# A change to a kernel

A Trainium2 kernel in raw Bass. Each change is traced through the code before it is run; then its result is given, and at the end why.

## The inputs

From the reference program:

~~~python
D_MODEL = 2048
BATCH = 1
SEQ = 256
DEPTH = 1
POOL_WIDTH = 1024
POOL_GROUPS = 4
POOL_WINDOWS = (2, 4, 8, 16)
POOL_GROUP_DIM = POOL_WIDTH // POOL_GROUPS
CONF_WIDTH = 1024
CONF_KERNEL = 31
SCONV_WIDTH = 1024
SCONV_KERNEL = 3
N_BRANCH = 3
OFF_POOL = POOL_WIDTH
OFF_CONF = OFF_POOL + 2 * CONF_WIDTH
OFF_SCONV = OFF_CONF + 3 * SCONV_WIDTH
D_IN = OFF_SCONV + N_BRANCH * D_MODEL
D_FF = 5504
FFN_KERNEL = 3
EPS = 1e-6
DEPTH_2 = 2
GRID_W = 64
CTX_LEN = 256
HD = 64
H_A = 8
D_A = H_A * HD
H_B = 12
HKV_B = 4
D_B = H_B * HD
KV_B = HKV_B * HD
H_C = 6
NOPE_C = 128
ROPE_DIM = 64
QK_C = NOPE_C + ROPE_DIM
V_C = 128
D_C = H_C * V_C
Q_LORA = 768
KV_LORA = 512
D_MIX = D_A + D_B + D_C
N_IN = 3 * D_A + D_B + 2 * KV_B + Q_LORA + KV_LORA + ROPE_DIM + D_MIX
NA_ROWS = 8
NA_COLS = 16
SW_WINDOW = 128
SW_BLOCK = 128
Q_BLOCK = 128
ROPE_BASE = 10000.0
ADA_SCALE = 0.5
NEG_INF = -1e30
_drawn_inputs = setup_inputs
def setup_inputs(seed=0):
    out = dict(first_inputs(seed))
    for name, value in second_inputs(seed + 1).items():
        if name != "x":
            out[name + "_2"] = value
    return out
def setup_inputs(seed=0):
    import zlib
    import numpy as np
    out = dict(_drawn_inputs(seed))
    spreads = {}
    factors = {'gate_b': 8.0,
     'pool_scale': 2.673,
     'conf_conv_b': 4.894,
     'conf_ln_g': 3.374,
     'conf_ln_b': 8.0,
     'ctx_2': 3.242,
     'norm_w_2': 8.0,
     'b_ada_2': 8.0,
     'qn_a_2': 8.0,
     'kn_a_2': 8.0,
     'rpb_a_2': 8.0,
     'qn_b_2': 8.0,
     'kn_b_2': 8.0,
     'sink_b_2': 8.0,
     'qa_norm_2': 8.0,
     'kva_norm_2': 8.0,
     'w_qb_2': 4.386,
     'qn_c_2': 8.0,
     'kn_c_2': 8.0}
    for name, (base, spread) in spreads.items():
        noise = np.random.default_rng([zlib.crc32(name.encode()), seed]).standard_normal(out[name].shape)
        drawn = base * np.exp(spread * noise) if base else spread * noise
        out[name] = __import__('jax').numpy.asarray(drawn.astype(out[name].dtype))
    for name, factor in factors.items():
        out[name] = (out[name] * factor).astype(out[name].dtype)
    return out
~~~

## The kernel

This version passes the check below. Parts that the changes do not touch are left out, as marked.

~~~python
from contextlib import ExitStack
import numpy as np
import concourse.bass as bass
from concourse import mybir
F32 = mybir.dt.float32
F32R = mybir.dt.float32r
ALU = mybir.AluOpType
ACT = mybir.ActivationFunctionType
AX_X = mybir.AxisListType.X
P = 128
D = 2048
S = 256
KD = D // P
EPS = 1e-6
SLOTS = 8
HI_SLOTS = 4
QW = 8 * P
# ... lines 18 to 22 left out
AHEAD = 3
# ... lines 24 to 38 left out
HD = 64
H_A, H_B, HKV_B, H_C = 8, 12, 4, 6
QK_C = 192
# ... lines 42 to 47 left out
NEG = -1e30
B_ORDER = [3 * (2 * t + a) + i for t in range(2) for i in range(3) for a in range(2)]
# ... lines 50 to 56 stand in the diff
    out = [dict(pre=[], mods=[], rows=[], fold=[], add=[]) for _ in range(n)]
    for t, (nq, m) in list(enumerate(zip(quarters, mods), 0)):
# ... lines 59 to 76 left out
FFN_WEAVE = [weave([2] * 2 * FF_GROUP + [1] * KD, m, lags=(0, 3, 4)) for m in MOD_GROUPS]
REST_WEAVE = weave([2] * 2 * FF_REST + [1] * KD, [0] * (2 * FF_REST + KD))
Z_SPLIT = [(2, 6, 8), (4, 5, 7)]
Z_BEFORE = 0
# ... lines 81 to 87 stand in the diff
    ROWS0[_name] = _n
    _n += sum(_m)
# ... lines 90 to 94 left out
FFN_BLOCK = [sum(map(sum, MOD_GROUPS[:g])) // 8 for g in range(FF_GROUPS)]
# ... lines 96 to 108 left out
assert 8 * len(BLOCKS) == sum(map(sum, MOD_GROUPS)) and sum(MOD_OUT) == 2 * KD and not Z_BEFORE
def row_mods(name):
    return sum(ROW_MODS.get(name, ()))
# ... lines 112 to 114 left out
for _l in range(LAYERS):
    _n = Z_SPLIT[_l]
    PHASES += [(f"z{_l}", 2 * _n[0] + Z_MODS[_l], _n[0]), (f"a{_l}", 24 + row_mods(f"a{_l}"), 12), (f"za{_l}", 2 * _n[1] + row_mods(f"za{_l}"), _n[1]),
               (f"b{_l}", 20 + row_mods(f"b{_l}"), 10), (f"zb{_l}", 2 * _n[2] + row_mods(f"zb{_l}"), _n[2]), (f"c{_l}", 22 + (2 * len(C1_ROWS) if _l else row_mods("c0")), 11), (f"kvb{_l}", 12, 12),
               (f"qb{_l}", 9, 9), (f"out{_l}", 32 + (0 if _l else sum(MOD_OUT)), 16)]
# ... lines 120 to 126 left out
    banks, free, last = [], [], {}
# ... lines 128 to 155 left out
    return of
SQ = _converted()
# ... lines 158 to 163 stand in the diff
          ("conf_w", KB * CONF_K), ("conf_b", KB), ("ln_g", KB), ("ln_b", KB), ("sconv_w", KB * SCONV_K),
          ("ffn_w", FF_CH * 2 * FF_K), ("final_g", KD), ("norm_w", LAYERS * KD), ("b_ada", LAYERS * 3 * KD), ("cvec", KD * 2),
# ... lines 166 to 185 left out
STAGES.insert(STAGES.index("out0"), "gains1")
# ... lines 187 to 200 left out
def build(nc, stream, xT, ctxT, params, consts, natten, out):
# ... lines 202 to 212 left out
    region("raw", SLOTS * QW * 4)
    region("whi", HI_SLOTS * QW * 4)
# ... lines 215 to 225 left out
    raw = sb("raw", [SLOTS, QW], F32, "raw")
    wlo = sb("wlo", [SLOTS, QW], F32R, "raw")
    whi = sb("whi", [HI_SLOTS, QW], F32R, "whi")
# ... lines 229 to 293 left out
    def cv(name, a=0, b=None):
        n = dict(CONSTS)[name]
        return con[:, CO[name] + a:CO[name] + (n if b is None else b)]
    with ExitStack() as ctx:
        psum = ctx.enter_context(nc.psum_tensor("psum", [P, 8, 512], F32))
        def sem(name):
            return ctx.enter_context(nc.semaphore(name))
# ... lines 301 to 306 stand in the diff
        gain_in = sem("gain_in")
# ... lines 308 to 414 left out
        def job(name, srcs, n, width, scale=(), cat=(), after=None, roped=False, eps=EPS, at_=None, pairs=None):
            nonlocal src_no, cat_no, pair_no
            jobs.append(dict(name=name, srcs=srcs, n=n, width=width, scale=scale, cat=cat, after=after,
# ... lines 418 to 425 left out
        def split_no(j):
            return sum(jobs[i]["name"] in SPLIT for i in range(j))
        JOBS_OF = {}
# ... lines 429 to 457 left out
        LORA_ADDS = {"ckv": (0, 3), "cq": (3, 5)}
# ... lines 459 to 461 left out
        def layer_jobs(l):
# ... lines 463 to 465 left out
            def heads(base, count, pname, width, roped):
                for k in range(count):
                    ap = qkv[:, base + k, 0:width]
                    job(pname, [(ap, halves, 0, P)], HD, width, scale=[(ap, pv(pname, l), 0, P)], roped=roped)
# ... lines 470 to 480 left out
            def latent_q():
                nonlocal src_no, cat_no
                latents_q.append(dict(src0=src_no, cat0=cat_no, width=chunks_w(l)))
# ... lines 484 to 509 left out
        def projections(name, l):
            w = chunks_w(l)
            tiles_, items = [], {}
# ... lines 513 to 534 left out
            else:
                for t in range(11):
                    tiles_.append((Q0[f"c{l}"] + (C1_WEAVE if l else ROW_WEAVE["c0"])[t]["pos"], 2, 8, hcat, 0, 2 * S if t < 5 else w, qkv, t + 6 if t < 5 else t - 5))
# ... lines 538 to 546 left out
                at_(5, "sum", ckv, 0, 1)
# ... lines 548 to 552 left out
                at_(k0 + 1, "rope", ROPES_OF[f"kpe{l}"][0])
# ... lines 554 to 564 left out
                for t in range(3):
                    late_ = int(t < 2)
                    for n, part in enumerate(("rope", 0, 1)):
                        at_(q0_ + 3 * t + n + 1, "csq", 3 + t, part)
                    at_(q0_ + 3 * t + 1, "rope", ROPES_OF[f"qc{l}"][t])
                    at_(q0_ + 3 * t + 4 + late_, "col", 3 + t, "heads")
                    at_(q0_ + 3 * t + 4 + late_, "qfin", t)
            order = ("sum", "kpe", "fin", "rope", "vt", "kfin", "cat", "lat", "col", "spread", "qfin", "sq", "part", "csq", "sqlo")
            for u in items:
                items[u].sort(key=lambda it: order.index(it[0]))
            steps = max(len(tiles_), max(items) + 1)
            return tiles_, [items.get(u, []) for u in range(steps)]
# ... lines 577 to 586 left out
        tiles_of_c = [projections("c", l)[0] for l in range(LAYERS)]
# ... lines 588 to 591 left out
        def pair_of(l, kind, c, qt):
            q0 = P * qt
# ... lines 594 to 596 left out
            u = dict(no=len(pairs), kind=kind, c=c, nk=nk, nt=nt, k0=k0, q0=q0, bias=None, swa=None, sink=None,
                     scale=(QK_C if kind == "c" else HD) ** -0.5)
            halves_ = [slice(HD * a, HD * a + HD) for a in range(2)]
            def queries(ap):
                return [ap[:, q0 + P * t:q0 + P * t + P] for t in range(nt)]
            if kind == "a":
                u.update(qk=[[(queries(qkv[r, c, :]), qkv[r, 4 + c, k0:k0 + nk]) for r in halves_]], v=[P * c, P * c + HD],
                         nv=HD, y=X[:, c, q0:q0 + P * nt])
# ... lines 605 to 607 left out
            elif kind == "b":
                t = c // 3
                u.update(qk=[[(queries(qkv[r, c, :]), qkv[r, 6 + t, k0:k0 + nk]) for r in halves_]], v=[P * t, P * t + HD],
                         nv=HD, y=X[:, 4 + c, q0:q0 + P * nt], sink=H_B * l + B_ORDER[2 * c])
# ... lines 612 to 614 left out
            else:
                u.update(qk=[[(queries(cqk[:, 2 * c + a, :]), cqk[:, KN + 2 * c + a, k0:k0 + nk]) for a in range(2)],
                             [(queries(cqk[r, QROPE + c, :]), cqk[r, KR + c, k0:k0 + nk]) for r in halves_]],
                         v=[P * (2 * c), P * (2 * c + 1)], nv=P, y=X[:, 10 + 2 * c:12 + 2 * c, q0:q0 + P * nt])
# ... lines 619 to 626 left out
        def column(name, no):
            n = 2 * pairs[no]["nt"]
            a = 8 * ("max", "minus", "total", "factor", "sink").index(name) + 4 * (no % 2)
# ... lines 630 to 636 left out
        def beside(kind, l):
            n, slots = len(PAIRS_OF[f"{kind}{l}"]), 4 * Z_SPLIT[l]["ab".index(kind) + 1]
# ... lines 639 to 641 left out
            z0 = sum(Z_SPLIT[l][:"ab".index(kind) + 1])
            for s, p in at.items():
# ... lines 644 to 657 left out
        def _(sp):
# ... lines 659 to 661 left out
            def first(n):
                sp.wait_ge(weights_used, n + 1)
                sp.dma_start(raw[:, n, :], stream[n]).then_inc(raw_in[n], 16)
# ... lines 665 to 680 left out
            def load(n0, i):
                for k in range(SLOTS):
                    n = n0 + SLOTS * i + k
                    sp.wait_ge(weights_used, n + 1)
                    src = stream[n] if isinstance(n, int) else \
                        stream[bass.ds(n, 1)].rearrange("a p c -> p (a c)")
                    sp.dma_start(raw[:, k, :], src).then_inc(raw_in[k], 16)
            n = SLOTS
            while n < NQ:
                turns = 0
                while n % SLOTS == 0 and n + SLOTS * (turns + 1) <= NQ and \
                        not any(n + SLOTS * turns + k in CHUNKS for k in range(SLOTS)):
                    turns += 1
                if turns:
                    repeat(sp, turns, lambda i: load(n, i))
                    n += SLOTS * turns
                else:
                    sp.wait_ge(weights_used, n + 1)
                    w = used(n, 0)
                    sp.dma_start(raw[:, n % SLOTS, 0:w], stream[n][:, 0:w]).then_inc(raw_in[n % SLOTS], 16)
# ... lines 701 to 707 left out
        def _(act):
            def hi(c, d=0):
                if isinstance(d, int) and c + d >= NC:
                    return
                s = SQ[c]
                slot = s % SLOTS
# ... lines 714 to 720 stand in the diff
                        hi(C0[name] + k + AHEAD, step * i)
                repeat(act, nq // step, body, peel)
            def squares(j, a, b):
                J = jobs[j]
                if J["name"] in SPLIT:
# ... lines 726 to 729 left out
                    act.activation(sq_hi[:, i + 1, 0:J["width"]], sq[:, i, 0:J["width"]], ACT.Copy).then_inc(sq_split, 1)
# ... lines 731 to 738 left out
            def lora_square(l, name, m):
                a0, _ = LORA_ADDS[name]
# ... lines 741 to 745 left out
                a = a0 + m - 1
# ... lines 747 to 753 left out
            def cat_hi_part(J, m):
# ... lines 755 to 757 left out
                for a, b, _, shift in parts:
                    if shift is None:
                        last = act.activation(cat[:, k, a:b], tmp[:, n % 2, a:b], ACT.Copy)
# ... lines 761 to 771 left out
            def piece(n, nb, cat, k, c0):
                act.wait_ge(piece_ready, n + nb + 1)
                act.activation(pick(cat, k, c0, c0 + S), tmp[:, n % 2, 0:S], ACT.Copy).then_inc(piece_hi, 1)
            def of_tile(func, dst, bank, s, d, no, nb, bias=0.0, width=S, scale=1.0, c0=0, done=sig_ready):
                act.wait_ge(weights_used, s + d + SLOTS + 1)
                act.wait_ge(sig_used, no + nb + 1)
                act.activation(dst[:, no % 2, 0:width], psum[:, bank, c0:c0 + width], func, bias=bias,
                               scale=scale).then_inc(done, 1)
            def square(no, ring, d, srcs, scales):
                for m, (ap, scale) in enumerate(zip(srcs, scales)):
                    last = act.activation(rsq[:, ring, S * m:S * m + S], ap(), ACT.Square, scale=scale)
                last.then_inc(rsq_ready, 1)
            def pair(j, m):
# ... lines 785 to 788 left out
                for i in range(2):
                    k = 2 * m + i
                    act.activation(hfull[:, n % 2, i, :], scaled[:, n % 2, i, :], ACT.Identity,
                                   scale=gain[:, k, c:c + 1], bias=ada_t[:, c, 48 * l + k:48 * l + k + 1])
                act.drain()
                act.activation(hcat[:, 2 * m:2 * m + 2, S * c:S * c + S], hfull[:, n % 2, :, :],
                               ACT.Copy).then_inc(h_hi, 1)
# ... lines 796 to 798 left out
            for i in range(X_PIECES):
                n = KD // X_PIECES
                act.wait_ge(x_in[i], 16)
                for k in range(n * i, n * i + n):
                    act.activation(hcat[:, k, S:2 * S], X[:, k, 0:S], ACT.Identity,
                                   scale=pv("norm1_g", k)).then_inc(xg_hi, 1)
# ... lines 805 to 820 left out
            act.activation(halves_r[:, :], halves, ACT.Copy).then_inc(halves_in, 1)
            def conf(i):
                for k in range(8):
                    if not (isinstance(i, int) and k + AHEAD < FRONT):
                        hi(C0["conf"] + k + AHEAD, 8 * i)
                    if k % 2 == 1:
                        act.wait_ge(h1_tmp, 4 * i + (k // 2 + 1))
                        act.activation(pick(hcat, 4 * i + k // 2, 0, S), tmp[:, k // 2 % 2, 0:S],
                                       ACT.Copy).then_inc(h1_hi, 1)
# ... lines 830 to 837 left out
            for k in range(16):
                hi(C0["pool"] + k + AHEAD)
                if k % 2 == 1:
                    t = k // 2
                    act.wait_ge(weights_used, Q0["pool"] + k + SLOTS + 1)
                    if t >= 2:
                        act.wait_ge(piece_ready, PIECE["pooled"] + t - 1)
                    act.activation(pool_input(t)[:, PADW:], psum[:, (T0["pool"] + t) % BANKS, 0:S],
                                   ACT.Copy).then_inc(pool_copied, 1)
# ... lines 847 to 849 left out
            def sconv(i):
                for k in range(24):
                    s, d = Q0["sconv"] + k, 24 * i
                    hi(C0["sconv"] + k + AHEAD, d)
# ... lines 854 to 857 left out
                    if k % 6 == 1:
                        of_tile(ACT.Copy, sig, bank, s, d, SIG["sconv"] + c, 4 * i, c0=S)
                    elif k % 2 == 1:
                        n = 2 * (4 * i + c) + (k % 6 == 5)
                        act.wait_ge(weights_used, s + d + SLOTS + 1)
                        if n >= 2:
                            act.wait_ge(sconv_added, n - 1)
                        act.activation(tmp[:, n % 2, S:2 * S], psum[:, bank, S:2 * S], ACT.Copy).then_inc(sconv_right, 1)
# ... lines 866 to 869 left out
            for k in range(2):
                hi(C0["mix"] + k + AHEAD)
                act.wait_ge(weights_used, Q0["mix"] + k + SLOTS + 1)
                for m in range(4):
                    t = 4 * k + m
                    act.activation(hcat[:, KB + t, S:2 * S], psum[:, BANK[T0["mix"] + t], 0:S], ACT.Identity,
                                   scale=pv("pool_scale", t)).then_inc(mixed_hi, 1)
            def branch(name, r):
                def body(i):
                    for k in range(24):
                        s, d = Q0[name] + k, 24 * i
                        hi(C0[name] + k + AHEAD, d)
# ... lines 882 to 885 left out
                        if k % 3 == 2:
# ... lines 887 to 889 left out
                            if name != "br_c":
                                act.wait_ge(weights_used, s + d + SLOTS + 1)
                                act.wait_ge(branch_added, SIG[name] - SIG["br_a"] + t + 8 * i)
                                act.activation(tmp[:, 0, S:2 * S], psum[:, (T0[name] + 2 * t + 1) % BANKS, S:2 * S],
                                               ACT.Copy).then_inc(branch_right, 1)
# ... lines 895 to 905 left out
            def ln_at(t):
# ... lines 907 to 918 left out
                elif t in (12, 13):
                    for k in four:
                        act.wait_ge(ln_ready, KB + k + 1)
                        act.activation(thirdcat[:, k, 0:S], conv[:, k, :], ACT.Copy).then_inc(ln_act, 1)
# ... lines 923 to 925 left out
            def y_hi(l, g):
# ... lines 927 to 931 left out
                act.activation(hcat[:, at:at + b - a, 0:chunks_w(l)], X[:, a:b, 0:chunks_w(l)], ACT.Copy).then_inc(ycat_hi, 1)
# ... lines 933 to 937 left out
            def wo(i):
                for k in range(8):
                    hi(C0["wo"] + k + AHEAD, 8 * i)
                    if k % 2 == 1:
# ... lines 942 to 944 left out
                        act.activation(pick(hcat, 4 * i + t, 0, S), pick(X, 4 * i + t, 0, S), ACT.Identity,
                                       scale=pv("norm2_g", 4 * i + t)).then_inc(norm2_hi, 1)
                        square(RS["wo"] + t, t % 2, d, [lambda: pick(X, 4 * i + t, 0, S)], [1.0])
            repeat(act, 4, wo)
            def ffn(weave_, c0, cb, n, g=0, at_=None, wide=None):
                for t, e in enumerate(weave_):
                    if wide is not None and 0 < t <= 2 * n:
                        ts = T0["ffn"] + 32 * wide + t - 1
                        act.wait_ge(weights_used, SQ[c0 + weave_[t - 1]["cpos"] + 1] + SLOTS + 1)
                        act.wait_ge(psum_free, BANKS + ts - 1)
                        act.activation(tmp[:, (t - 1) % 2, S:2 * S], psum[:, BANK[ts], S:2 * S], ACT.Copy).then_inc(up_right, 1)
# ... lines 956 to 993 left out
            def norm_extra(t):
                k = t - 2
                if 0 <= k < KD:
                    act.wait_ge(h2_tmp, k + 1)
                    act.activation(hcat[:, k, S:2 * S], h2_stage(k), ACT.Copy).then_inc(h2_hi, 1)
# ... lines 999 to 1003 left out
            def projected(name, l):
                tiles_, items = projections(name, l)
                first = T0[f"{name}{l}"]
                for u, (s, nq) in enumerate(t[0:2] for t in tiles_):
                    hi(SQ.index(s) + AHEAD)
# ... lines 1009 to 1011 left out
                    for_heads(items[u], first, l)
                    if nq == 2:
                        hi(SQ.index(s) + 1 + AHEAD)
                    if name == "c" and u in VC_TILES:
                        if u == VC_TILES[0]:
                            act.wait_ge(psum_free, copied(first, u - 1))
                        act.wait_ge(weights_used, s + SLOTS + 1)
                        act.activation(qkv[:, tiles_[u][7], :], psum[:, BANK[first + u], :], ACT.Copy).then_inc(psum_free, 1)
                if name == "a":
                    for n, t in enumerate(value_order(l)):
                        if n < 3:
                            act.wait_ge(values_made, 3 * l + n + 1)
                        else:
                            act.wait_ge(weights_used, tiles_[11][0] + 1 + SLOTS + 1)
                        act.activation(vtok[:, t, 0:4 * P], psum[:, BANK[first + V_TILES[t]], :],
                                       ACT.Copy).then_inc(psum_free, 1)
                        act.drain().then_inc(vt_used, 1)
                return items[len(tiles_):]
            def for_heads(todo, first, l):
                for it in sorted(todo, key=lambda it: it[0] not in ("sq", "part", "csq")):
# ... lines 1032 to 1037 left out
                    elif it[0] == "vt":
                        n = it[1]
                        act.wait_ge(vt_ready, turned(n) + 1)
                        act.activation(vtok[:, :, vts[n][1]:vts[n][1] + P],
                                       psum[:, 7, :].rearrange("p (t c) -> p t c", t=4),
                                       ACT.Copy).then_inc(vt_used, 1)
# ... lines 1044 to 1051 left out
                    elif it[0] == "lat":
                        L, m = latents_q[l], it[1]
                        act.wait_ge(psum_free, copied(first, 10))
                        act.activation(hcat[:, 10 + m, 0:L["width"]], qkv[:, m, 0:L["width"]], ACT.Identity,
                                       scale=pv("qa_norm", 6 * l + m)).then_inc(cat_hi, 1)
            def head_squares(l, p, part, first):
# ... lines 1058 to 1063 left out
                elif part == "rope":
                    tile_ = 23 + 3 * (p - 3)
                    act.wait_ge(weights_used, tiles_of_c[l][tile_][0] + SLOTS + 1)
# ... lines 1067 to 1080 left out
            def probabilities(no):
                u = pairs[no]
                nk, nt, qt = u["nk"], u["nt"], u["q0"] // P
# ... lines 1084 to 1087 left out
                for h in range(2):
                    for t in range(nt):
# ... lines 1090 to 1092 left out
                        scale = u["scale"]
                        if u["kind"] == "c":
                            scale = q_factor[:, 2 * u["c"] + h, qt + t:qt + t + 1]
                        last = act.activation(probs[:, no % 2, h, nk * t:nk * t + nk],
                                              psum[:, s_bank(no) + h, nk * t:nk * t + nk], ACT.Exp, bias=minus[:, i:i + 1],
                                              scale=scale, accum_out=total[:, i:i + 1])
                last.then_inc(exp_ready, 1)
            def transposed(no):
# ... lines 1101 to 1103 left out
                act.activation(probsT[:, :, :], psum[:, T_BANK:T_BANK + 2, :], ACT.Copy).then_inc(pt_ready, 1)
            def gate(l, z):
                name, t = Z_TILE[l][z]
                of_tile(ACT.Tanh, tmp, BANK[T0[name] + t], SQ[C0[name] + 2 * t + 1], 0, SIG[f"z{l}"] + z, 0,
                        width=chunks_w(l), scale=0.5)
            def z_beside(kind, l, carry):
                name, us = f"z{kind}{l}", PAIRS_OF[f"{kind}{l}"]
                at = beside(kind, l)
                z0 = sum(Z_SPLIT[l][:"ab".index(kind) + 1])
                n = Z_SPLIT[l]["ab".index(kind) + 1]
                for s in range(4 * n):
# ... lines 1115 to 1117 left out
                    if s % 2 == 0:
                        hi(C0[name] + s // 2 + AHEAD)
# ... lines 1120 to 1126 left out
            for l in range(LAYERS):
                w = chunks_w(l)
                if l == 0:
                    hi(C0["z0"] + AHEAD)
# ... lines 1131 to 1167 left out
                for t, e in enumerate(OUT_WEAVE):
                    for k in range(2 if t < KD - 1 else 1):
                        hi(C0["out0"] + 2 * t + k + AHEAD)
# ... lines 1171 to 1177 left out
        def _(vec):
            def fence():
                vec.drain()
            def stage(name):
# ... lines 1182 to 1187 stand in the diff
                vec.wait_ge(hi_ready, c + (d if dc is None else dc) + 1)
                n = used(s, d)
                vec.tensor_tensor(wlo[:, slot, 0:n], raw[:, slot, 0:n], whi[:, c % HI_SLOTS, 0:n].bitcast(F32),
                                  ALU.subtract).then_inc(lo_ready, 1)
            def tile_done(s, d):
                vec.wait_ge(weights_used, s + d + SLOTS + 1)
            def axpy(dst, src, scalar):
                return vec.scalar_tensor_tensor(dst, src, scalar, dst, ALU.mult, ALU.add)
            def deviation(j, between=None):
# ... lines 1197 to 1209 left out
                for ap, weight, p0, p1 in J["scale"]:
# ... lines 1211 to 1285 left out
            def conf(i):
                for k in range(8):
# ... lines 1288 to 1306 left out
                    if not (isinstance(i, int) and k + AHEAD < FRONT):
                        lo(C0["conf"] + k + AHEAD, d)
# ... lines 1309 to 1332 left out
            for k in range(16):
                lo(C0["pool"] + k + AHEAD)
# ... lines 1335 to 1355 left out
            def sconv(i):
                for k in range(24):
                    s, d = Q0["sconv"] + k, 24 * i
                    lo(C0["sconv"] + k + AHEAD, d)
# ... lines 1360 to 1651 left out
            def gate0_products(name, e, out):
                for pos, a in e["mods"]:
# ... lines 1654 to 1656 left out
                    vec.wait_ge(raw_in[s % SLOTS], 16 * (s // SLOTS + 1))
# ... lines 1658 to 1664 left out
            def gate1_products(e):
                for pos, a in e["mods"]:
# ... lines 1667 to 1669 left out
                    vec.wait_ge(raw_in[s % SLOTS], 16 * (s // SLOTS + 1))
# ... lines 1671 to 1681 left out
            def projected(name, l):
                tiles_, items = projections(name, l)
# ... lines 1684 to 1713 left out
            def for_heads(todo, l):
                lows = [it[1] for it in todo if it[0] == "sqlo"]
# ... lines 1716 to 1756 left out
            def maxima(no):
# ... lines 1758 to 1765 left out
                    vec.scalar_tensor_tensor(ps[:, :, 0:S], bias[:, n % BIASES, :, :], 1.0 / u["scale"], ps[:, :, 0:S],
                                             ALU.mult, ALU.add)
# ... lines 1768 to 1779 left out
                elif u["sink"] is None:
                    vec.tensor_scalar(negmax, top_, -u["scale"], None, ALU.mult).then_inc(max_ready, 1)
                else:
                    sink = sinks[:, u["sink"]:u["sink"] + 4:3].unsqueeze(2).to_broadcast([P, 2, nt])
                    vec.scalar_tensor_tensor(negmax, top_, -u["scale"], sink, ALU.mult, ALU.min).then_inc(max_ready, 1)
# ... lines 1785 to 1813 left out
            def z_beside(kind, l, carry):
                name, us = f"z{kind}{l}", PAIRS_OF[f"{kind}{l}"]
                at = beside(kind, l)
                z0 = sum(Z_SPLIT[l][:"ab".index(kind) + 1])
                n = Z_SPLIT[l]["ab".index(kind) + 1]
                pending = None
                for s in range(4 * n):
# ... lines 1821 to 1825 left out
                    if s % 2 == 0:
                        pending = C0[name] + s // 2 + AHEAD
# ... lines 1828 to 1843 left out
            for l in range(LAYERS):
                w = chunks_w(l)
                if l == 0:
                    lo(C0["z0"] + AHEAD)
# ... lines 1848 to 1877 left out
                for p in range(n + 3):
                    if p < n:
                        maxima(us[p])
                    if p == 0:
                        lo(C0[f"out{l}"] - 1 + AHEAD)
# ... lines 1883 to 1913 left out
                def row_products(e):
                    for pos, a in e["mods"]:
                        s, (j, n, half_) = Q0["out0"] + pos, OUT_ROWS[a]
                        vec.wait_ge(raw_in[s % SLOTS], 16 * (s // SLOTS + 1))
                        for c in range(n):
# ... lines 1919 to 1923 left out
                            last = vec.tensor_tensor_reduce(row_product[:, (a + c) % 2, :], raw[:, s % SLOTS, :],
                                                            row[:, QW * half_:QW * half_ + QW], 1.0, start, ALU.mult, ALU.add, total)
                        last.then_inc(gate_mods, 1)
                def out_tiles(i):
                    for k in range(8):
                        lo(C0["out1"] + k + AHEAD, 8 * i)
# ... lines 1930 to 1937 left out
                else:
                    gains(1)
                    vec.wait_ge(crow_in, 32)
                    for t, e in enumerate(OUT_WEAVE):
                        row_products(e)
                        if t:
                            lo(C0["out0"] + 2 * t + AHEAD - 1)
                        lo(C0["out0"] + 2 * t + AHEAD)
                        s = Q0["out0"] + e["pos"] + 1
                        out_tile(0, t, BANK[T0["out0"] + t], s, 0)
# ... lines 1948 to 1960 stand in the diff
                        kk = (k0 + 8 * q + k) % KD
# ... lines 1962 to 1971 left out
                            beside_(2 * q + k // 4)
# ... lines 1973 to 1979 stand in the diff
                        last = wide_chunk(s + q, BANK[ts], c0, k, (k0 + 8 * q + k) % KD, q == 0 and k == 0, q == 1 and k == 7)
# ... lines 1981 to 1999 left out
            def mod_quarters(mods, q0, d):
                for m, (pos, a) in enumerate(mods):
                    s, q = q0 + pos, a % 8
                    if m % 2 == 0:
                        for s_ in (q0 + pos_ for pos_, _ in mods[m:m + 2]):
                            pe.wait_ge(raw_in[s_ % SLOTS], 16 * (s_ // SLOTS + 1) + 16 // SLOTS * d)
                    for k in range(2):
                        j = 2 * q + k
                        g = j % 4
                        last = pe.matmul(psum[32 * g:32 * g + 32, 4 + a // 8 % 2, :], cs[:, j, :],
                                         raw[:, s % SLOTS, 512 * k:512 * k + 512], start=(j < 4), stop=(j >= 12))
# ... lines 2011 to 2017 left out
            def first_two(name, ready):
                s, t, width = C0[name], T0[name], S
                pe.wait_ge(psum_free, FREE[t + 1])
                def one(tile_, kk):
                    h, l_ = weight(s + 2 * tile_ + kk // 8, P * (kk % 8))
                    dst = psum[:, (t + tile_) % BANKS, 0:width]
# ... lines 2024 to 2030 stand in the diff
                        last = one(0, kk)
                    if kk == 7:
                        last.then_inc(weights_used, 1)
# ... lines 2034 to 2040 stand in the diff
            def pair_ready(j, kk):
                if kk % 2 == 0:
# ... lines 2043 to 2049 stand in the diff
                    h, l_ = weight(s, P * k)
                    pe.matmul(dst, h, hcat[:, kk, S:2 * S], start=(kk == 0), stop=False)
# ... lines 2052 to 2079 left out
            pe.sem_inc(weights_used, SLOTS)
            HC = (hcat, 0, 2 * S, S)
# ... lines 2082 to 2088 stand in the diff
                pe.matmul(psum[:, 0, 0:S], h, hcat[:, kk, 3 * S:4 * S], start=False, stop=False)
                last = pe.matmul(psum[:, 0, 0:S], l_, hcat[:, kk, S:2 * S], start=False, stop=(kk == KD - 1))
# ... lines 2091 to 2099 left out
            tiles("pool", 8, 8, *HC)
            tiles("sconv", 24, 12, *HC, wide=True)
# ... lines 2102 to 2108 stand in the diff
                    dst = psum[:, BANK[T0["mix"] + t], 0:S]
                    for c in range(2):
# ... lines 2111 to 2116 left out
            def down_chunk(bank, s, kk, first, last):
                h, l_ = weight(s, P * kk)
                pe.matmul(psum[:, bank, :], h, thirdcat[:, kk, :], start=first, stop=False)
# ... lines 2120 to 2126 stand in the diff
                    else:
                        last = wide_chunk(s, BANK[ts], c0, k, k0 + k, k == 0, k == 7)
# ... lines 2129 to 2153 left out
            branch("br_b", thirdcat, 0, S, 0)
            wide_tile(C0["wo"], 0, T0["wo"], 0, S, ready=lambda q: pe.wait_ge(piece_lo, PIECE["acc"] + 8 * q + 8 + 2))
# ... lines 2156 to 2162 stand in the diff
            def late(q0, d, t0, td, nch, ready, halved, count):
                for first in (True, False):
                    if not first:
                        ready()
                    for t in range(count):
                        if first:
# ... lines 2169 to 2175 stand in the diff
                            h, l_ = weight(q0 + t, P * kk)
                            dst = psum[:, (t0 + t) % BANKS, 0:S]
# ... lines 2178 to 2182 left out
            def ffn(weave_, c0, q0, t0, cb, block0, n, g=0, at_=None, first=None, wide=False, group=None):
# ... lines 2184 to 2188 left out
                for t, e in enumerate(weave_):
# ... lines 2190 to 2203 left out
                    mod_quarters(e["mods"], q0, 0)
# ... lines 2205 to 2215 left out
            def projected(name, l):
                tiles_, items = projections(name, l)
                first = T0[f"{name}{l}"]
                for u, (s, nq, nch, cat, k0, w) in enumerate(t[0:6] for t in tiles_):
                    if u == 1 and PAIRS_OF[f"{name}{l}"][0]:
                        pe.wait_ge(o_used, PAIRS_OF[f"{name}{l}"][0])
                    for_heads(items[u], first, l)
# ... lines 2223 to 2232 left out
                    if name == "a" and u in V_TILES:
                        value_chunks(l, SQ.index(s), u, rows)
                        continue
                    tile(SQ.index(s), 0, first + u, 0, cat, 0, 2 * S, w, nq=nq, nch=nch, k0=k0, ready=ready,
                         rows=rows, rows_made=gate1_mods if l else gate0_mods, made=0 if l else ROWS0.get(f"{name}0", 0))
# ... lines 2238 to 2244 stand in the diff
                        if part == 0:
                            pe.wait_ge(psum_free, FREE[ts])
                        for c in range(2):
# ... lines 2248 to 2252 left out
                            if rows and q == 1 and c == 1 and t == value_order(l)[-1]:
                                pe.wait_ge(gate0_mods, ROWS0["a0"] + rows[-1][1] + 1)
# ... lines 2255 to 2258 left out
            def for_heads(todo, first, l):
                for it in todo:
                    if it[0] == "sum":
# ... lines 2262 to 2350 left out
            def z_beside(kind, l, carry):
                name, us = f"z{kind}{l}", PAIRS_OF[f"{kind}{l}"]
                at = beside(kind, l)
                def slot(s):
# ... lines 2355 to 2363 left out
                for t in range(Z_SPLIT[l]["ab".index(kind) + 1]):
                    rows = ROW_WEAVE[name][t]["mods"] if name in ROW_WEAVE else ()
                    tile(C0[name] + 2 * t, 0, T0[name] + t, 0, hcat, 0, 2 * S, chunks_w(l),
                         beside_=lambda h: slot(4 * t + h), rows=rows, rows_made=gate0_mods, made=ROWS0.get(name, 0))
# ... lines 2368 to 2382 left out
            def last_out0(c, quarters=(0, 1), between=None):
                s, bank = C0["out0"] + OUT_WEAVE[-1]["cpos"], 5 if c else BANK[T0["out0"] + KD - 1]
# ... lines 2385 to 2391 stand in the diff
                        dst, x0, y = psum[:, bank, 0:S], S * c, hcat[:, (kk + Y_PLACE) % KD, :]
# ... lines 2393 to 2400 left out
            def out_chunks(l, t, a, b, rows=()):
                s, ts, w = C0[f"out{l}"] + 2 * t, T0[f"out{l}"] + t, chunks_w(l)
                dst = psum[:, BANK[ts], 0:w]
                if a == 0:
# ... lines 2405 to 2411 stand in the diff
                        pe.wait_ge(gate_mods, rows[-1][1] + 1)
# ... lines 2413 to 2485 left out
        def _(pool):
# ... lines 2487 to 2569 left out
            pool.wait_ge(weights_used, Q0["wo"] + 31 + SLOTS + 1)
# ... lines 2571 to 2582 left out
            def biases_in(name):
                for n in PAIRS_OF[name]:
                    b = pairs[n]["bias"]
                    if b is not None:
                        if b >= BIASES:
                            prev = next(u for u in pairs if u["bias"] == b - BIASES)
# ... lines 2589 to 2594 stand in the diff
            def rope(l, n):
                r = ROPES_OF[f"b{l}"][n]
                t = tmp[:, r % 2, 0:S]
                pool.wait_ge(swapped_ready, 8 * l + n + 1)
                pool.tensor_tensor(t, t, cv("sin"), ALU.mult)
                pool.tensor_tensor(ropes[r], ropes[r], cv("cos"), ALU.mult)
                pool.drain()
                pool.tensor_tensor(ropes[r], ropes[r], t, ALU.add)
                pool.drain().then_inc(rope_done, 1)
# ... lines 2604 to 2618 left out
            def lora_add(l, name, m):
                a0, adds = LORA_ADDS[name]
# ... lines 2621 to 2623 left out
                pool.tensor_tensor(acc, acc, sq[:, (a0 + m - 1) % 2, 0:w], ALU.add)
# ... lines 2625 to 2649 left out
            for l in range(LAYERS):
# ... lines 2651 to 2655 left out
                    crow0_load(0)
                else:
# ... lines 2658 to 2665 stand in the diff
                latents(l)
                if l == 0:
# ... lines 2668 to 2692 left out
def _stream(w):
# ... lines 2694 to 2727 left out
    for l in range(LAYERS):
# ... lines 2729 to 2732 left out
        na, nb = Z_SPLIT[l][0], sum(Z_SPLIT[l][:2])
# ... lines 2734 to 2782 left out
def _consts():
# ... lines 2784 to 2787 left out
    sign = np.where(np.arange(P) % (2 * q) < q, -1.0, 1.0)[:, None]
# ... lines 2789 to 2797 left out
    f = {"ident": ident, "ones": ones, "halves": halves, "cos": np.cos(ang), "sin": sign * np.sin(ang),
# ... lines 2799 to 2816 left out
def kernel(**inputs):
    import concourse.bacc as bacc
    from concourse.bass_utils import run_bass_kernel_spmd
    w = {k: np.asarray(v) for k, v in inputs.items()}
    arrays = {
        "stream": _stream(w), "xT": _tokens(w["x"][0]), "ctxT": _tokens(w["ctx_2"][0]), "params": _params(w),
# ... lines 2823 to 2825 left out
    args = [nc.dram_tensor(f"in_{n}", a.shape, mybir.dt.from_np(a.dtype), kind="ExternalInput").ap()
            for n, a in arrays.items()]
    out = nc.dram_tensor("out_x", (P, KD, S), F32, kind="ExternalOutput").ap()
    build(nc, *args, out)
    r = run_bass_kernel_spmd(nc, [{f"in_{n}": a for n, a in arrays.items()}], core_ids=[0])
    got = r.results[0]["out_x"]
    return got.transpose(2, 1, 0).reshape(1, S, D)
~~~

## The check

Each version is built for the chip and then run in the instruction-level simulator with its race detector on. The run must end, and the outputs must be finite and agree with the reference within bounds. A version can fail by a data race, a semaphore race, a deadlock, NaN or inf, wrong values, a read of memory that it has not written, or a refusal by the build. The simulator fills memory that was never written with NaN and refuses most reads of bytes that still belong to an earlier tile.

## Change 1, to the kernel above

~~~diff
--- before.py
+++ after.py
@@ -50,7 +50,7 @@
 ADA_BLOCKS = LAYERS * 3 * D // 512
 MOD_FEW = [0, 0, 0, 4] * 4 + [0] * LATE + [0, 4, 0, 0, 0, 4, 0, 0, 0, 0, 0, 0, 0]
 MOD_FEWER = [0, 0, 0, 4] * 4 + [0] * KD
-MOD_GROUPS = [MOD_FEW] * 4 + [MOD_FEWER]
+MOD_GROUPS = [MOD_FEWER, MOD_FEW, MOD_FEW, MOD_FEW, MOD_FEWER]
 assert all(len(m) == 2 * FF_GROUP + KD for m in MOD_GROUPS)
 def weave(quarters, mods, before=0, lags=(0, 1, 2)):
     out, pos, cpos, a, n = [], 0, 0, 0, len(quarters)
@@ -81,7 +81,7 @@
 Z_FRONT = [[4], [4, 5, 6, 7]]
 Z_CONV = [[[], [5, 6]], [[], [8], [9], [10]]]
 A1_PAIRS = [(4,), (5, 6), (7,), (8,)]
-ROW_MODS = dict(a0=[2, 2, 0, 0, 0, 0, 0, 0, 0, 0, 1, 1], za0=[1] * 6, b0=[2, 2, 0, 0, 0, 0, 0, 0, 0, 0], c0=[2, 2, 0, 2, 2, 2, 1, 1, 2, 1, 1])
+ROW_MODS = dict(a0=[2, 2, 0, 0, 0, 0, 0, 0, 0, 0, 1, 1], za0=[1] * 6, b0=[2, 2, 1, 1, 1, 1, 1, 1, 1, 1], c0=[2, 2, 0, 2, 2, 2, 1, 1, 2, 1, 1])
 ROW_WEAVE = {name: weave([2] * len(m), m) for name, m in ROW_MODS.items()}
 ROWS0, _n = {}, 0
 for _name, _m in ROW_MODS.items():
@@ -158,6 +158,9 @@
 NC = len(SQ)
 C0 = {name: next(c for c, s in enumerate(SQ) if s >= Q0[name]) for name, _, _ in PHASES}
 FFN_C = 3 * KD
+DMA_LO = [C0["b0"] + k for k in range(5, 21)]
+def lows_made(c):
+    return c + 1 - sum(x <= c for x in DMA_LO)
 def used(s, d):
     return P * CHUNKS.get(s, 8) if isinstance(d, int) and d == 0 else QW
 PARAMS = [("norm1_g", KD), ("norm2_g", KD), ("gate_b", 3 * KD), ("pool_scale", KB),
@@ -301,6 +304,8 @@
         raw_in = [sem(f"raw_in{i}") for i in range(SLOTS)]
         hi_ready = sem("hi_ready")
         lo_ready = sem("lo_ready")
+        lo_added = [sem(f"lo_added{i}") for i in range(HI_SLOTS)]
+        sign_turned = sem("sign_turned")
         weights_used = sem("weights_used")
         psum_free = sem("psum_free")
         params_in = sem("params_in")
@@ -714,7 +719,15 @@
                 act.wait_ge(raw_in[slot], 16 * (s // SLOTS + 1) + 16 // SLOTS * d)
                 act.wait_ge(weights_used, (SQ[c - HI_SLOTS] + SLOTS if c >= HI_SLOTS else HI_SLOTS + c) + d + 1)
                 n = used(s, d)
-                act.activation(whi[:, c % HI_SLOTS, 0:n], raw[:, slot, 0:n], ACT.Copy).then_inc(hi_ready, 1)
+                sign = -1.0 if c in DMA_LO else 1.0
+                act.activation(whi[:, c % HI_SLOTS, 0:n], raw[:, slot, 0:n], ACT.Copy, scale=sign).then_inc(hi_ready, 1)
+                if c - 1 in DMA_LO:
+                    turn_sign(c - 1)
+            def turn_sign(c):
+                n = DMA_LO.index(c)
+                high = whi[:, c % HI_SLOTS, :]
+                act.wait_ge(lo_added[n % HI_SLOTS], 16 * (n // HI_SLOTS + 1))
+                act.activation(high, high.bitcast(F32), ACT.Copy, scale=-1.0).then_inc(sign_turned, 1)
             def plain(name, nq, step, peel=0):
                 def body(i):
                     for k in range(step):
@@ -1182,6 +1195,8 @@
                 vec.drain().then_inc(vector_stage, 1)
             def lo(c, d=0, dc=None):
                 if isinstance(d, int) and c + d >= NC:
+                    return
+                if c in DMA_LO:
                     return
                 s = SQ[c]
                 slot = s % SLOTS
@@ -1948,13 +1963,18 @@
                         vec.drain().then_inc(x_tile, 1)
         @block.tensor
         def _(pe):
+            def lows(c, d=0):
+                if c in DMA_LO:
+                    pe.wait_ge(sign_turned, DMA_LO.index(c) + 1)
+                else:
+                    pe.wait_ge(lo_ready, lows_made(c) + d)
             def weight(c, col, n=P):
                 return whi[:, c % HI_SLOTS, col:col + n], wlo[:, SQ[c] % SLOTS, col:col + n]
             def tile(s, d, ts, td, cat, c0, loff, width, nq=2, nch=8, k0=0, ready=None, beside_=None, rows=(), rows_made=None, made=0):
                 pe.wait_ge(psum_free, FREE[ts] + td)
                 dst = psum[:, BANK[ts], 0:width]
                 for q in range(nq):
-                    pe.wait_ge(lo_ready, s + q + d + 1)
+                    lows(s + q, d)
                     if ready:
                         ready(q)
                     for k in range(nch):
@@ -1973,7 +1993,7 @@
             def wide_tile(s, d, ts, td, c0, k0=0, ready=None):
                 pe.wait_ge(psum_free, FREE[ts] + td)
                 for q in range(2):
-                    pe.wait_ge(lo_ready, s + q + d + 1)
+                    lows(s + q, d)
                     if ready:
                         ready(q)
                     for k in range(8):
@@ -2024,7 +2044,7 @@
                     pe.matmul(dst, h, hcat[:, kk, 0:width], start=(kk == 0), stop=False)
                     pe.matmul(dst, h, hcat[:, kk, 2 * S:2 * S + width], start=False, stop=False)
                     return pe.matmul(dst, l_, hcat[:, kk, 0:width], start=False, stop=(kk == KD - 1))
-                pe.wait_ge(lo_ready, s + 1)
+                lows(s)
                 for k in range(0, KD, 2):
                     ready(k)
                     for kk in (k, k + 1):
@@ -2034,7 +2054,7 @@
                     if kk == KD - 1:
                         last.then_inc(weights_used, 2)
                     if k in (0, 8):
-                        pe.wait_ge(lo_ready, s + 3 + k // 8)
+                        lows(s + 2 + k // 8)
                     for kk in (k, k + 1):
                         last = one(1, kk)
                 last.then_inc(weights_used, 1)
@@ -2043,7 +2063,7 @@
                     pe.wait_ge(h_lo, jobs[j]["pair0"] + kk // 2 + 3)
             def ctx_part(tile_, q):
                 s = C0["z0"] + 2 * tile_ + q
-                pe.wait_ge(lo_ready, s + 1)
+                lows(s)
                 dst = psum[:, (T0["z0"] + tile_) % BANKS, S:2 * S]
                 for k in range(8):
                     kk = 8 * q + k
@@ -2082,7 +2102,7 @@
             pe.wait_ge(psum_free, 1)
             for kk in range(KD):
                 if kk % 8 == 0:
-                    pe.wait_ge(lo_ready, kk // 8 + 1)
+                    lows(kk // 8)
                 pe.wait_ge(xg_lo, kk + 1)
                 h, l_ = weight(kk // 8, P * (kk % 8))
                 pe.matmul(psum[:, 0, 0:S], h, hcat[:, kk, S:2 * S], start=(kk == 0), stop=False)
@@ -2102,7 +2122,7 @@
             pe.wait_ge(piece_lo, PIECE["sconv"] + 2)
             for k in range(2):
                 s = C0["mix"] + k
-                pe.wait_ge(lo_ready, s + 1)
+                lows(s)
                 for m in range(4):
                     t = 4 * k + m
                     pe.wait_ge(psum_free, FREE[T0["mix"] + t])
@@ -2120,7 +2140,7 @@
                 return pe.matmul(psum[:, bank, 0:S], l_, thirdcat[:, kk, 0:S], start=False, stop=last)
             def branch_tile(s, ts, cat, c0, k0):
                 pe.wait_ge(psum_free, FREE[ts])
-                pe.wait_ge(lo_ready, s + 1)
+                lows(s)
                 for k in range(8):
                     if cat is thirdcat:
                         last = down_chunk(BANK[ts], s, k, k == 0, k == 7)
@@ -2156,7 +2176,7 @@
             tiles("wo", 16, 4, hcat, S, 2 * S, S, skip=1, wide=True)
             def down_tile(s, d, ts, td, nch):
                 pe.wait_ge(psum_free, FREE[ts] + td)
-                pe.wait_ge(lo_ready, s + d + 1)
+                lows(s, d)
                 for kk in range(nch):
                     last = down_chunk(BANK[ts], s, kk, kk == 0, kk == nch - 1)
                 last.then_inc(weights_used, 1)
@@ -2169,7 +2189,7 @@
                             pe.wait_ge(psum_free, t0 + t + td + 1)
                         for kk in range(nch - 1) if first else (nch - 1,):
                             if first and kk == 0:
-                                pe.wait_ge(lo_ready, q0 + t + d + 1)
+                                lows(q0 + t, d)
                             if halved:
                                 last = down_chunk((t0 + t) % BANKS, q0 + t, kk, kk == 0, not first)
                                 continue
@@ -2238,7 +2258,7 @@
                 return items[len(tiles_):]
             def value_chunks(l, s, u, rows):
                 for q in range(2):
-                    pe.wait_ge(lo_ready, s + q + 1)
+                    lows(s + q)
                     part = 2 * (u - V_TILES[0]) + q
                     for t in value_order(l):
                         ts = T0[f"a{l}"] + V_TILES[t]
@@ -2385,7 +2405,7 @@
                 if not c:
                     pe.wait_ge(psum_free, FREE[T0["out0"] + KD - 1])
                 for q in quarters:
-                    pe.wait_ge(lo_ready, s + q + 1)
+                    lows(s + q)
                     for k in range(8):
                         kk = 8 * q + k
                         h, l_ = weight(s + q, P * k)
@@ -2405,7 +2425,7 @@
                     pe.wait_ge(psum_free, FREE[ts])
                 for kk in range(a, b):
                     if kk in (a, 8):
-                        pe.wait_ge(lo_ready, s + kk // 8 + 1)
+                        lows(s + kk // 8)
                     if kk in [first for first, _ in YCAT]:
                         pe.wait_ge(ycat_lo, len(YCAT) * l + sum(first <= kk for first, _ in YCAT))
                     if rows and kk == KD - 1:
@@ -2589,6 +2609,11 @@
                             pool.wait_ge(max_ready, prev["no"] + 1)
                         l, c, qt = biases[b]
                         pool.dma_start(bias[:, b % BIASES, :, :], natten[l, c, qt]).then_inc(bias_in[b % BIASES], 16)
+            def lo_by_dma(n):
+                c = DMA_LO[n]
+                pool.wait_ge(hi_ready, c + 1)
+                pool.dma_start(raw[:, SQ[c] % SLOTS, :], whi[:, c % HI_SLOTS, :].bitcast(F32),
+                               accum_op=ALU.add).then_inc(lo_added[n % HI_SLOTS], 16)
             def crow0_load(half_):
                 src = c_dram[:, QW * half_:QW * half_ + QW].unsqueeze(0).to_broadcast([P, 2, QW])
                 pool.dma_start(crow0[:, :, :], src).then_inc(crow0_in, 16)
@@ -2658,8 +2683,14 @@
                     pool.dma_start(crow1[:, :], c_dram[0].unsqueeze(0).to_broadcast([P, P * KD])).then_inc(crow1_in, 16)
                 pool.wait_ge(vt_used, VTS_OF[f"a{l}"][1] + 1)
                 biases_in(f"a{l}")
-                for n in range(len(JOBS_OF[f"b{l}"])):
-                    rope(l, n)
+                items = projections("b", l)[1]
+                for u in range(len(items)):
+                    for c in (C0[f"b{l}"] + 2 * u + AHEAD, C0[f"b{l}"] + 2 * u + 1 + AHEAD):
+                        if c in DMA_LO:
+                            lo_by_dma(DMA_LO.index(c))
+                    for it in items[u]:
+                        if it[0] == "rope":
+                            rope(l, it[2] - 8 * l)
                 if l == 0:
                     pool.wait_ge(gate0_mods, ROW_CHUNKS)
                     crow0_load(1)
~~~

### Trace

1. Hunks in order.
- `MOD_GROUPS`: group 0 goes from `MOD_FEW` to `MOD_FEWER`.
- `ROW_MODS["b0"]`: eight zeros become ones.
- `DMA_LO`, `lows_made`: sixteen chunks and a count correction.
- Semaphores `lo_added[0..3]`, `sign_turned`.
- ScalarE `hi`: scale -1 on those chunks, then `turn_sign(c - 1)` in place in `whi`.
- VectorE `lo`: returns early for those chunks.
- PE: each printed `lo_ready` wait becomes `lows(...)`.
- Pool: `lo_by_dma` accumulates `whi` into `raw`; the rope loop follows `projections("b", l)[1]`.

2. Chunk coverage. `DMA_LO` is b0+5 to b0+20. The Pool loop names b0+2u+3 and b0+2u+4: u=0 gives 3, 4 (neither in the list), u=1 gives 5, 6, u=4 gives 11, 12, u=8 gives 19, 20. All sixteen are issued once if the item list has at least nine steps, which ten tiles guarantee. ScalarE reaches `hi(b0+21)` at the first half of tile 9, so `turn_sign(b0+20)` is issued. Coverage closes.

3. Arithmetic. `whi` = -round(raw); the DMA makes raw = raw - high, which is the low part; `turn_sign` restores +high. `wlo` is another view of the `raw` region, so PE reads those bytes. The store is fp32, not a float32r rounding, but the remainder is already short. The accumulate is issued from Pool, the engine that the Trainium skill (DMA page) requires for accumulating, and both sides are F32 with `.bitcast(F32)`, so nothing is cast. The DMA touches SBUF only.

4. Ordering on `raw` and `whi`. ScalarE waits `raw_in`, reads raw and increments `hi_ready`; Pool waits `hi_ready >= c + 1`, so the fill and the ScalarE read precede the accumulate. `turn_sign` waits `16 * (n // HI_SLOTS + 1)`, a full count. PE waits `sign_turned >= index + 1`. Could DMA n+4 share `lo_added[n % 4]` in flight with n? `hi(c+4)` waits on `weights_used` for chunk c, which follows `sign_turned` and therefore DMA n. Only one is in flight per semaphore. The SP refill waits on `weights_used` too. No race appears.

5. Counts. For b0+4, `lows_made` is c+1; for b0+21, c+1-16, and VectorE has made exactly that many. First tile: `lows(0)` gives 1, as before. `lo_ready, s + 3 + k // 8` becomes `lows(s + 2 + k // 8)`, the same number. Looped calls pass d separately; layer 1 bases lie beyond the whole list and subtract 16 constantly. The counts close.

6. Does the new Pool interleave block? At u, Pool waits for `hi(b0+2u+4)` before the ropes of step u. That `hi` waits for chunk b0+2u, the first quarter of tile u, after `for_heads(items[u])` on PE. ScalarE's `turn_sign(b0+2u+3)` needs the DMA issued at the start of Pool step u, after the ropes of u-1, which need only earlier work. The cycle closes if a step-u item on PE or ScalarE waits for a step-u rope. The b items and the rope's `it[2]` are left out. No cycle is shown here.

7. Modulation counts. `MOD_FEW` sums to 16+8=24, `MOD_FEWER` to 16. Before: 4×24+16=112, 14 blocks. After: 16+3×24+16=104, 13 blocks. `FFN_BLOCK` is 0, 2, 5, 8, 11, all whole. The assertion `8 * len(BLOCKS) == sum(...)` needs `BLOCKS` to follow; its definition is left out. `len(m)` still agrees, since both lists were already legal.

8. Row counts. a0: 6; za0: 6; b0: 4; c0: 16. Before, a0+za0+b0=16 and c0=16. `crow0_load(half_)` copies only `QW * half_:QW * half_ + QW`, one half of the contraction for both conditions. Pool loads half 0 before the phase, and after all b ropes does `pool.wait_ge(gate0_mods, ROW_CHUNKS)` then `crow0_load(1)`. The passing split 16/16 sits exactly at the b0/c0 boundary: as many rows for half 0 as for half 1.

9. After the change b0 holds 12, so 24 row quarters precede the reload and 16 follow. A 128-output chunk has 2048 inputs, two quarters of 1024, one per half. A 24/16 split cannot supply both halves equally. With 40 quarters there are 20 per half, so quarter 20 of the row order needs half 1 inside b0. By hand: b0 starts at 12; tile 0 ends at 14, tile 1 at 16, tiles 2 to 5 at 20, tile 6 brings quarter 20.

10. Following that: VectorE's row work in b0 at about tile 6 would await the second `crow0_in` increment. Pool issues it only after its whole b loop, including `lo_by_dma` for b0+17 to b0+20. Those wait on `hi_ready`, which waits on `weights_used` for b0+13 to b0+16. The b0 rows occupy stream slots that PE releases in order, behind its `gate0_mods` wait on `rows_made`. VectorE waits for Pool, Pool for ScalarE, ScalarE for PE, PE for VectorE. No hunk moves `crow0_load(1)`.

11. The lines defining `ROW_CHUNKS`, `BLOCKS` and the row-to-half map are left out, so the wait inside `gate0_products` is not seen. Were the map fixed rather than derived, the assertion or wrong values would be the alternatives.

12. Weighing. The accumulate, sign turn, slot reuse and PE counts hold on the printed lines. The weak place is the row load: 24 quarters before a half reload that is still placed after b0. Most likely met first is a mutual wait in b0; the Pool rope coupling of step 6 adds to the same kind of risk. If the hidden row map does accommodate the split, the riskiest new access is the in-place accumulate into `raw`, closed by `act.wait_ge(lo_added[n % HI_SLOTS], ...)`. The forecast is a hang, with moderate confidence.

Verdict before the run: it deadlocks (chance of passing: 45 in 100).

### Result

The version read memory that it had not written, or went out of bounds.

~~~text
RuntimeError: Attempt to read data for sbuf tensor wlo_50 (id: 7) accessed memory that's potentially conflicting with
  - raw_49 (line 215, 
~~~

## Trying a fix

The message says that a read through `wlo` met bytes that belong to `raw`; the rest of it is cut. Both are views of the region "raw". For an ordinary chunk, `lo` reads `raw` and writes the difference through `wlo`, so the bytes change hands before PE's `weight` reads them. For `DMA_LO`, `lo` now returns early. `lo_by_dma` accumulates through `raw`, `turn_sign` rewrites only `whi`, and PE then reads `wlo`. The semaphores order this, but no write through `wlo` follows the DMA. Step 3 took the shared bytes as sufficient. An accumulate through `wlo` would itself read it too early. One repair is a write through `wlo` after `lo_added` and before `sign_turned`. `turn_sign` stands exactly there, and its copy also stores float32r. `weight` is the only printed reader of `wlo`.

~~~diff
--- before.py
+++ after.py
@@ -728,4 +728,6 @@
                 high = whi[:, c % HI_SLOTS, :]
                 act.wait_ge(lo_added[n % HI_SLOTS], 16 * (n // HI_SLOTS + 1))
+                slot = SQ[c] % SLOTS
+                act.activation(wlo[:, slot, :], raw[:, slot, :], ACT.Copy)
                 act.activation(high, high.bitcast(F32), ACT.Copy, scale=-1.0).then_inc(sign_turned, 1)
             def plain(name, nq, step, peel=0):
~~~

The copy reads `raw` after the full DMA count and writes `wlo` before the increment that PE awaits, so the view is owned when read. It adds no semaphore or space, and the slot refill still waits for `weights_used`. The remaining risk is a fault hidden behind this one: the row reload after the b loop, with 24 row quarters now ahead of it, could still hang in `b0`. That keeps the forecast moderate. Chance of passing: 66 in 100.

The patched version deadlocked.

~~~text
DeadlockException: Deadlock detected!
simulate(): machine quiescent with 6 timeline(s) still parked — deadlock:
  Core 0: PL waits for ACT, ACT waits for DVE, DVE waits for PL.
  The program has branches, so an instruction said to be still to come may never run.
  Core 0: PL is stuck at I-33733 (DMACopy, kernel.py:2617): hi_ready (Sem108) is 598 and must be >= 599. ACT I-4109 (Activation, kernel.py:723) would add 1, but comes 2 instructions after I-4106, where ACT is stuck; 229 more instructions would add to it.
  Core 0: ACT is stuck at I-4106 (Activation, kernel.py:768): stat_ready (Sem144) is 18 and must be >= 19. DVE I-11020 (TensorScalarPtr, kernel.py:1217) would add 1, but comes 7 instructions after I-11014, where DVE is stuck; 23 more instructions would add to it.
[cut]
~~~

### A second try, on top of the first

The first fault is gone, and one that it hid now shows; the message is cut. Pool's DMA for c = 598 needs `hi_ready` 599. ScalarE issues that `hi` shortly after its `stat_ready` wait, so it is the second of step u, b0+2u+4, behind `for_heads(items[u])`. VectorE owes `stat_ready` 19 and waits for Pool: for the second `crow0_in` increment, which stands behind the whole b loop. Step 10 described this wait of VectorE for Pool. The ropes can go first. The DMAs can follow, because `turn_sign(b0+2u+3)` comes only after the heads, and `turn_sign(b0+2u+4)` a step later. Steps 8 to 10 show the slip: `crow0_load(1)` stands behind the whole loop, though rows now reach 24 in b0. It belongs before the first step whose earlier rows number `ROW_CHUNKS`; the old place stays if none does.

~~~diff
--- before.py
+++ after.py
@@ -2687,12 +2687,16 @@
                 biases_in(f"a{l}")
                 items = projections("b", l)[1]
+                reload = [u for u in range(10) if ROWS0["b0"] + sum(ROW_MODS["b0"][:u]) >= ROW_CHUNKS]
                 for u in range(len(items)):
+                    if l == 0 and u in reload[:1]:
+                        pool.wait_ge(gate0_mods, ROW_CHUNKS)
+                        crow0_load(1)
+                    for it in items[u]:
+                        if it[0] == "rope":
+                            rope(l, it[2] - 8 * l)
                     for c in (C0[f"b{l}"] + 2 * u + AHEAD, C0[f"b{l}"] + 2 * u + 1 + AHEAD):
                         if c in DMA_LO:
                             lo_by_dma(DMA_LO.index(c))
-                    for it in items[u]:
-                        if it[0] == "rope":
-                            rope(l, it[2] - 8 * l)
-                if l == 0:
+                if l == 0 and not reload:
                     pool.wait_ge(gate0_mods, ROW_CHUNKS)
                     crow0_load(1)
~~~

With `crow0_load(1)` ahead of that step's DMAs, VectorE can publish its statistic, ScalarE passes the heads and issues the second `hi`, and the DMA follows. If `ROW_CHUNKS` is 20, the reload falls before step 6, after exactly 20 rows; its wait still guards the old half. The risks are left-out lines: a rope that needs a later tile, or row products made a step earlier or later than assumed. A numerical fault could also still be hidden. Chance of passing: 66 in 100.

The patched version passed the check.

The run confirms both name ownership and the absence of a deadlock; the patched version was not run on a chip. The rope order rests on left-out VectorE lines, and the reload hunk on the left-out `ROW_CHUNKS`; neither was tested alone, so the rope order is not proven needed. The copy only stores the remainder that the DMA left, over the same bytes and under the name `wlo`: it meets the checker's rule, and no printed line shows a fault of a chip that it removes. The patch adds sixteen copies to ScalarE's work, and a step's DMAs now start after its ropes. The accumulate by DMA stays.

## Why change 1 failed

The checker ties bytes to the tensor name that last wrote them; the message, the description of the check and the first patched run agree with this. Before the change, VectorE's own write through `wlo` in `lo` met it. On the printed lines this is a matter of names: both views cover the same bytes, and full counts and then `sign_turned` order the DMA before PE.

The second rule is for an engine's queue: what stands first must not wait, through other engines, for what stands behind it. In the old version the 16 rows up to the end of b0 all used half 0, so none of them waited for the `crow0_load(1)` that stands behind the ropes.

The trace in hindsight. Step 3 went wrong: "`wlo` is another view of the `raw` region, so PE reads those bytes." It took a shared address as enough and never asked who writes them under the name `wlo`. Step 4 checked only ordering. Step 12 counted the accumulate among what holds.

The verdict named a deadlock, and one did stand behind the first fault, but the reported cycle has three engines, Pool, ScalarE and VectorE. It shares with the cycle of step 10 VectorE's wait for Pool and Pool's wait for ScalarE, but closes without PE. Step 10 stated the deciding condition, VectorE's wait for the second `crow0_in` increment; the message names VectorE's wait for Pool, but the part that would name the semaphore is cut; step 12 ranked this row load first.

The first run did not report the row imbalance of steps 9 and 10; the deadlock of the first patched version did. By their count, quarter 20 comes at b0 tile 6, while chunk `C0["b0"] + 5` belongs to tile 2, at 17 row quarters, so the name fault is met earlier. The pass came with the reload hunk in place.

To carry over. When a change moves the production of an aliased buffer to another instruction, check that the last write before each read goes through the reader's tensor name; in this checker equal addresses and correct semaphores are not enough. When it also puts waits into another engine's queue, check which work now stands behind them and whether the awaited engine needs that work.
